# Rebalancing the first-norm and first-tile work across engines, skewing the two opening projections, and reordering the RWKV prep and fill steps

A Trainium2 kernel in raw Bass, reviewed for correctness before it was run.

## The reference

~~~python
import jax, jax.numpy as jnp
from jax import lax
import numpy as np
D_MODEL = 2048
BATCH = 1
SEQ = 512
DEPTH = 1
HEAD_DIM = 64
ATTN_HEADS = 16
ATTN_KV_HEADS = 4
ATTN_GROUP = ATTN_HEADS // ATTN_KV_HEADS
ATTN_WIDTH = ATTN_HEADS * HEAD_DIM
KV_WIDTH = ATTN_KV_HEADS * HEAD_DIM
WINDOW = 128
BLOCK = 128
RWKV_HEADS = 16
RWKV_HEAD_SIZE = 64
RWKV_WIDTH = RWKV_HEADS * RWKV_HEAD_SIZE
DECAY_RANK = 64
ICLR_RANK = 64
VRES_RANK = 32
GATE_RANK = 160
SHIFT_WIDTH = 3 * RWKV_WIDTH + DECAY_RANK + ICLR_RANK + GATE_RANK
FFN_HIDDEN = -(-8 * D_MODEL // (3 * 256)) * 256
IN_SPLITS = (ATTN_WIDTH, KV_WIDTH, KV_WIDTH, SHIFT_WIDTH, D_MODEL, D_MODEL)
N_IN = sum(IN_SPLITS)
NORM_EPS = 1e-5
LNX_EPS = 64e-5
kernel_name = 'hybrid_swa_sink_alibi_rwkv7_gated_swiglu'
def split_last(t, sizes):
    idx = np.cumsum(np.array(sizes))[:-1].tolist()
    return jnp.split(t, idx, axis=-1)
def rms_norm(x, g):
    x32 = x.astype(jnp.float32)
    y = x32 * lax.rsqrt(jnp.mean(x32 * x32, axis=-1, keepdims=True) + NORM_EPS)
    return (y * g.astype(jnp.float32)).astype(x.dtype)
def token_shift_mix(p, mu):
    prev = jnp.pad(p, ((0, 0), (1, 0), (0, 0)))[:, :-1]
    return p + (prev - p) * mu
def alibi_slopes():
    return jnp.exp2(-8.0 * jnp.arange(1, ATTN_HEADS + 1, dtype=jnp.float32) / ATTN_HEADS)
def sliding_window_attention(q, k, v, sinks):
    B, T, _ = q.shape
    nb = T // BLOCK
    qb = q.reshape(B, nb, BLOCK, ATTN_KV_HEADS, ATTN_GROUP, HEAD_DIM)
    kb = k.reshape(B, nb, BLOCK, ATTN_KV_HEADS, HEAD_DIM)
    vb = v.reshape(B, nb, BLOCK, ATTN_KV_HEADS, HEAD_DIM)
    def with_prev(t):
        prev = jnp.concatenate([jnp.zeros_like(t[:, :1]), t[:, :-1]], axis=1)
        return jnp.concatenate([prev, t], axis=2)
    kw, vw = with_prev(kb), with_prev(vb)
    s = jnp.einsum('bnqkgd,bnskd->bnkgqs', qb, kw).astype(jnp.float32) * (HEAD_DIM ** -0.5)
    qi = jnp.arange(BLOCK)[:, None]
    kj = jnp.arange(2 * BLOCK)[None, :]
    dist = BLOCK + qi - kj
    kpos = (jnp.arange(nb)[:, None] - 1) * BLOCK + jnp.arange(2 * BLOCK)[None, :]
    valid = ((dist >= 0) & (dist < WINDOW))[None] & (kpos >= 0)[:, None, :]
    slopes = alibi_slopes().reshape(ATTN_KV_HEADS, ATTN_GROUP)
    s = s - slopes[:, :, None, None] * dist.astype(jnp.float32)
    s = jnp.where(valid[None, :, None, None], s, -jnp.inf)
    sink = jnp.broadcast_to(sinks.astype(jnp.float32).reshape(ATTN_KV_HEADS, ATTN_GROUP, 1, 1),
                            s.shape[:-1] + (1,))
    p = jax.nn.softmax(jnp.concatenate([s, sink], axis=-1), axis=-1)[..., :-1]
    o = jnp.einsum('bnkgqs,bnskd->bnqkgd', p.astype(v.dtype), vw)
    return o.reshape(B, T, ATTN_WIDTH)
def rwkv7_time_mix(r, k, v, dw, da, dg, decay_up, decay_bias, iclr_up, iclr_bias, gate_up,
                   k_k, k_a, r_k, lnx_w, lnx_b):
    B, T, C = r.shape
    H, N = RWKV_HEADS, RWKV_HEAD_SIZE
    f32 = jnp.float32
    w_log = -jax.nn.softplus(-(decay_bias + jnp.tanh(dw) @ decay_up).astype(f32)) - 0.5
    decay = jnp.exp(-jnp.exp(w_log))
    a = jax.nn.sigmoid((iclr_bias + da @ iclr_up).astype(f32))
    g = jax.nn.sigmoid(dg) @ gate_up
    kk = (k * k_k).astype(f32).reshape(B, T, H, N)
    kk = kk / jnp.maximum(jnp.sqrt(jnp.sum(kk * kk, axis=-1, keepdims=True)), 1e-12)
    k_mod = k.astype(f32) * (1.0 + (a - 1.0) * k_a.astype(f32))
    def heads_tm(t):
        return t.astype(f32).reshape(B, T, H, N).transpose(1, 0, 2, 3)
    def step(S, inp):
        r_t, w_t, k_t, v_t, kk_t, a_t = inp
        sa = jnp.einsum('bhij,bhj->bhi', S, -kk_t)
        S = (S * w_t[:, :, None, :] + sa[..., None] * (kk_t * a_t)[:, :, None, :]
             + v_t[..., None] * k_t[:, :, None, :])
        return S, jnp.einsum('bhij,bhj->bhi', S, r_t)
    S0 = jnp.zeros((B, H, N, N), f32)
    _, y = lax.scan(step, S0, (heads_tm(r), heads_tm(decay), heads_tm(k_mod), heads_tm(v),
                               kk.transpose(1, 0, 2, 3), heads_tm(a)))
    y = y.transpose(1, 0, 2, 3)
    mean = jnp.mean(y, axis=-1, keepdims=True)
    var = jnp.mean(jnp.square(y - mean), axis=-1, keepdims=True)
    y = ((y - mean) * lax.rsqrt(var + LNX_EPS)).reshape(B, T, C)
    y = y * lnx_w.astype(f32) + lnx_b.astype(f32)
    r4 = r.astype(f32).reshape(B, T, H, N)
    bonus = jnp.sum(r4 * k_mod.reshape(B, T, H, N) * r_k.astype(f32), axis=-1, keepdims=True)
    y = y + (bonus * v.astype(f32).reshape(B, T, H, N)).reshape(B, T, C)
    return y.astype(r.dtype) * g
def setup_inputs(seed: int = 0) -> dict:
    key = jax.random.key(seed)
    ks = jax.random.split(key, 32)
    L, D, C = DEPTH, D_MODEL, RWKV_WIDTH
    def nrm(k, shape, scale):
        return jax.random.normal(k, shape, jnp.float32) * scale
    def uni(k, shape, lo, hi):
        return jax.random.uniform(k, shape, jnp.float32, lo, hi)
    return {
        'x': nrm(ks[0], (BATCH, SEQ, D), 1.0),
        'norm_mix': 1.0 + nrm(ks[1], (L, D), 0.02),
        'norm_ffn': 1.0 + nrm(ks[2], (L, D), 0.02),
        'norm_final': 1.0 + nrm(ks[3], (D,), 0.02),
        'w_in': nrm(ks[4], (L, D, N_IN), D ** -0.5),
        'attn_sinks': nrm(ks[5], (L, ATTN_HEADS), 0.5),
        'tshift_mix': uni(ks[6], (L, SHIFT_WIDTH), 0.0, 1.0),
        'decay_up': nrm(ks[7], (L, DECAY_RANK, C), 0.1 * DECAY_RANK ** -0.5),
        'decay_bias': uni(ks[8], (L, C), -5.0, 1.0),
        'iclr_up': nrm(ks[9], (L, ICLR_RANK, C), 0.1 * ICLR_RANK ** -0.5),
        'iclr_bias': nrm(ks[10], (L, C), 0.1),
        'gate_up': nrm(ks[11], (L, GATE_RANK, C), GATE_RANK ** -0.5),
        'k_k': 0.85 + nrm(ks[12], (L, C), 0.05),
        'k_a': 1.0 + nrm(ks[13], (L, C), 0.05),
        'r_k': nrm(ks[14], (L, RWKV_HEADS, RWKV_HEAD_SIZE), 0.1),
        'lnx_w': 1.0 + nrm(ks[15], (L, C), 0.02),
        'lnx_b': nrm(ks[16], (L, C), 0.02),
        'vres_down': nrm(ks[17], (L - 1, D, VRES_RANK), D ** -0.5),
        'vres_mix': uni(ks[18], (L - 1, VRES_RANK), 0.0, 1.0),
        'vres_up': nrm(ks[19], (L - 1, VRES_RANK, C), VRES_RANK ** -0.5),
        'vres_bias': 1.0 + nrm(ks[20], (L - 1, C), 0.1),
        'w_branch_attn': nrm(ks[21], (L, ATTN_WIDTH, D), ATTN_WIDTH ** -0.5),
        'w_branch_rwkv': nrm(ks[22], (L, C, D), C ** -0.5),
        'w_out': nrm(ks[23], (L, D, D), D ** -0.5),
        'ffn_gate': nrm(ks[24], (L, D, FFN_HIDDEN), D ** -0.5),
        'ffn_up': nrm(ks[25], (L, D, FFN_HIDDEN), D ** -0.5),
        'ffn_down': nrm(ks[26], (L, FFN_HIDDEN, D), FFN_HIDDEN ** -0.5),
    }
def reference(x, norm_mix, norm_ffn, norm_final, w_in, attn_sinks, tshift_mix, decay_up,
              decay_bias, iclr_up, iclr_bias, gate_up, k_k, k_a, r_k, lnx_w, lnx_b,
              vres_down, vres_mix, vres_up, vres_bias, w_branch_attn, w_branch_rwkv, w_out,
              ffn_gate, ffn_up, ffn_down):
    v_first = None
    for l in range(DEPTH):
        h = rms_norm(x, norm_mix[l])
        p = h @ w_in[l]
        q, k_att, v_att, rw, gate_a, gate_b = split_last(p, IN_SPLITS)
        rw = token_shift_mix(rw, tshift_mix[l])
        r, k, v, dw, da, dg = split_last(
            rw, (RWKV_WIDTH, RWKV_WIDTH, RWKV_WIDTH, DECAY_RANK, ICLR_RANK, GATE_RANK))
        if l == 0:
            v_first = v
        else:
            dv = token_shift_mix(h @ vres_down[l - 1], vres_mix[l - 1])
            v = v + (v_first - v) * jax.nn.sigmoid(vres_bias[l - 1] + dv @ vres_up[l - 1])
        y_attn = sliding_window_attention(q, k_att, v_att, attn_sinks[l])
        y_rwkv = rwkv7_time_mix(r, k, v, dw, da, dg, decay_up[l], decay_bias[l], iclr_up[l],
                                iclr_bias[l], gate_up[l], k_k[l], k_a[l], r_k[l],
                                lnx_w[l], lnx_b[l])
        merged = (jax.nn.sigmoid(gate_a) * (y_attn @ w_branch_attn[l])
                  + jax.nn.sigmoid(gate_b) * (y_rwkv @ w_branch_rwkv[l]))
        x = x + merged @ w_out[l]
        h = rms_norm(x, norm_ffn[l])
        x = x + (jax.nn.silu(h @ ffn_gate[l]) * (h @ ffn_up[l])) @ ffn_down[l]
    return rms_norm(x, norm_final)
_drawn_inputs = setup_inputs
def setup_inputs(seed=0):
    import zlib
    import numpy as np
    out = dict(_drawn_inputs(seed))
    spreads = {}
    factors = {'norm_mix': 4.288,
     'norm_ffn': 13.488,
     'norm_final': 25.405,
     'attn_sinks': 154.244,
     'decay_up': 22.786,
     'iclr_up': 4.41,
     'iclr_bias': 4.307,
     'k_k': 45.403,
     'k_a': 3.442,
     'lnx_w': 64.0,
     'lnx_b': 64.0}
    for name, (base, spread) in spreads.items():
        noise = np.random.default_rng([zlib.crc32(name.encode()), seed]).standard_normal(out[name].shape)
        drawn = base * np.exp(spread * noise) if base else spread * noise
        out[name] = __import__('jax').numpy.asarray(drawn.astype(out[name].dtype))
    for name, factor in factors.items():
        out[name] = (out[name] * factor).astype(out[name].dtype)
    return out
~~~

## The kernel before

This version passed the check below.

Parts that the change does not touch are left out, as marked.

~~~python
import math
from contextlib import ExitStack
import numpy as np
import concourse.bass as bass
from concourse import mybir
P = 128
D_MODEL, T_SEQ = 2048, 512
KD = D_MODEL // P
HEADS, HD = 16, 64
KV_HEADS = 4
GROUP = HEADS // KV_HEADS
WIDTH = HEADS * HD
KV_WIDTH = KV_HEADS * HD
PAIRS = WIDTH // P
BLOCK = 128
NB = T_SEQ // BLOCK
CHUNK = 64
CHUNKS = T_SEQ // CHUNK
LEVELS = 5
HALF = P // 2
LAMBDA = math.exp(-0.5)
DECAY_RANK, ICLR_RANK, GATE_RANK = 64, 64, 160
FFN_HIDDEN = -(-8 * D_MODEL // (3 * 256)) * 256
GROUPS_F = 4
FG = FFN_HIDDEN // P // GROUPS_F
NORM_EPS, LNX_EPS = 1e-5, 64e-5
SLOT = KD * P
DSLOT = FG * P
STAGES = KV_HEADS // 2
ATT_TILES = 2 + GROUP
LOW0 = STAGES * ATT_TILES
N_LOW = 3
RW0 = LOW0 + N_LOW
RW_TILES = 7
MERGE0 = RW0 + PAIRS * RW_TILES
OUT0 = MERGE0 + KD
FFN0 = OUT0 + KD
FGRP = 2 * FG + KD
C_MUK, C_MUR, C_MUV, C_DB, C_IB, C_KK, C_KA, C_RK, C_LW, C_LB = range(10)
NCST = 10
UNITS = 2 * NB
ATT_FILL = ({"scores": 8, "probs": 4}, {"scores": 4, "probs": 2})
FILL_TILE0 = (ATT_TILES, LOW0, RW0)
for _g in range(STAGES):
    assert UNITS * sum(ATT_FILL[_g].values()) == (FILL_TILE0[_g + 1] - FILL_TILE0[_g]) * KD
FILL = {"prep": 4, "solve": 2, "level_a": 2, "level_b": 1, "rhs": 2, "u": 2, "state": 1,
        "y": 1, "center": 2}
assert (FILL["prep"] + FILL["solve"] + LEVELS * (FILL["level_a"] + FILL["level_b"])
        + CHUNKS * (FILL["rhs"] + FILL["u"] + FILL["state"]) + FILL["y"] + FILL["center"]) == 4 * KD
def index(i, per, off):
    return i * per + off, off % 2, i * (per // 2) + off // 2
def ffn_index(g, i, off):
    off += FFN0
    return g * FGRP + i * 2 + off, off % 2, g * (FGRP // 2) + i + off // 2
class Arena:
    def __init__(self, nc, at):
        self.nc, self.at = nc, at
# ... lines 58 to 62 left out
def build_layer(nc, xT, w_slots, w_ups, w_gu, w_down, norms, pair_cst, low_mu,
                sinks, consts, scan_lq, level_masks, att_cst, out):
    f32, f32r, u8 = mybir.dt.float32, mybir.dt.float32r, mybir.dt.uint8
    ALU, ACT = mybir.AluOpType, mybir.ActivationFunctionType
    AX = mybir.AxisListType.X
    MUL, ADD, SUB = ALU.mult, ALU.add, ALU.subtract
    V, A, PE = nc.vector, nc.scalar, nc.tensor
    gates_dram = nc.dram_tensor("gates_dram", (4 * PAIRS, P, T_SEQ), f32, kind="Internal").ap()
    y_dram = nc.dram_tensor("y_dram", (2 * PAIRS, P, T_SEQ), f32, kind="Internal").ap()
    x2_dram = nc.dram_tensor("x2_dram", (KD, P, T_SEQ), f32, kind="Internal").ap()
# ... lines 73 to 78 left out
    cst = keep("cst", [5, P])
    ident, ones, head_ones, head_mean, head_center = (cst[:, i, :] for i in range(5))
    norm_g = keep("norm_g", [3, KD])
    front = Arena(nc, keep.at)
    low = [front(f"low{i}", [T_SEQ]) for i in range(3)]
    lowmu = front("lowmu", [3])
    rstd1 = front("rstd1", [T_SEQ])
    proj = front("proj", [T_SEQ + 1])
    tmp1 = front("tmp1", [T_SEQ])
    ups = [front(f"ups{i}", [3, P]) for i in range(2)]
    start = Arena(nc, front.at)
    X = start("X", [KD, T_SEQ])
    sq = [start(f"sq{i}", [T_SEQ]) for i in range(4)]
    sqacc1 = start("sqacc1", [T_SEQ])
    qkv = Arena(nc, front.at)
    qT = [qkv(f"qT{g}", [GROUP, T_SEQ]) for g in range(STAGES)]
    kT = [qkv(f"kT{g}", [BLOCK + T_SEQ]) for g in range(STAGES)]
    vT = [qkv(f"vT{g}", [T_SEQ]) for g in range(STAGES)]
    vtok = [qkv(f"vtok{g}", [NB + 1, P]) for g in range(STAGES)]
    assert qkv.at <= start.at
    att = Arena(nc, start.at)
    probs = [att(f"probs{i}", [GROUP, 2 * BLOCK]) for i in range(2)]
    pT = att("pT", [2, T_SEQ])
# ... lines 102 to 123 left out
    Y = rw("Y", [2, NB, P])
# ... lines 125 to 129 left out
    S, SA = rw("S", [P]), rw("SA", [P])
# ... lines 131 to 150 left out
    assert ffn.at <= merged_end
    assert max(rw.at, att.at, back.at, late.at, fend.at) <= nc.sbuf_usable_end
    with ExitStack() as ctx:
        def sem(name):
            return ctx.enter_context(nc.semaphore(name))
        dense = [ctx.enter_context(nc.psum_tensor(f"dense{i}", [P, T_SEQ], f32)) for i in range(2)]
        R = [ctx.enter_context(nc.psum_tensor(f"work{i}", [P, T_SEQ], f32)) for i in range(6)]
        RA, RB = (R[3], R[5]), (R[4], R[0])
        raw_loaded = [sem(f"raw_loaded{s}") for s in range(2)]
        hi_ready, lo_ready = sem("hi_ready"), sem("lo_ready")
        tile_done = sem("tile_done")
        evacuated = sem("evacuated")
        cst_loaded, att_loaded, rw_loaded = sem("cst_loaded"), sem("att_loaded"), sem("rw_loaded")
        norms_loaded = sem("norms_loaded")
        x_loaded = [sem(f"x_loaded{g}") for g in range(KD // 2)]
        sq_ready, sq_used, ss_done = sem("sq_ready"), sem("sq_used"), sem("ss_done")
        ms_ready, rms_ready = sem("ms_ready"), sem("rms_ready")
        h_hi_ready, h_lo_ready = sem("h_hi_ready"), sem("h_lo_ready")
        low_ready, shifted = sem("low_ready"), sem("shifted")
        zeroed = sem("zeroed")
        vt_done, vtok_ready = sem("vt_done"), sem("vtok_ready")
        scores_done, stats_ready, exp_done = sem("scores_done"), sem("stats_ready"), sem("exp_done")
        probs_ready, pt_done, pt_read = sem("probs_ready"), sem("pt_done"), sem("pt_read")
        pv_done, pv_read = sem("pv_done"), sem("pv_read")
        yatt_stored = sem("yatt_stored")
        ups_loaded = [sem(f"ups_loaded{s}") for s in range(2)]
        cp_ready, ups_done, up_read = sem("cp_ready"), sem("ups_done"), sem("up_read")
        cum_ready, exps_ready = sem("cum_ready"), sem("exps_ready")
        ksq_ready, kn_done, kn_read, kn_root = (
            sem("ksq_ready"), sem("kn_done"), sem("kn_read"), sem("kn_root"))
# ... lines 181 to 212 left out
        fin_ready, fsq_ready, out_ready, out_stored = (
            sem("fin_ready"), sem("fsq_ready"), sem("out_ready"), sem("out_stored"))
        def by_block(ap):
            return ap.rearrange("p (t n) -> p t n", t=NB)
        def R_half(bank):
            return bank[:, 0:NB * HALF].rearrange("p (t n) -> p t n", t=NB)
        def second_halves(ap, level):
            dims = "p t" if len(ap.shape) == 3 else "p"
            split = ap.rearrange(f"{dims} (g two n) -> {dims} g two n", two=2, n=2 << level)
            return split[:, :, :, 1, :] if len(ap.shape) == 3 else split[:, :, 1, :]
        def wide(ap, n):
            return ap.unsqueeze(1).to_broadcast([P, n, ap.shape[-1]])
        def tile_of(buf, m):
            return buf[:, m, :] if isinstance(m, int) else buf[:, bass.ds(m, 1), :].rearrange(
                "p a n -> p (a n)")
        class Fill:
            def __init__(self, step, counts=FILL):
                self.pos, self.step, self.counts = 0, step, counts
            def __call__(self, place):
# ... lines 232 to 236 left out
        def _(sp):
            def load(ix, src=None, cols=SLOT):
                n, s, _ = ix
                src = w_slots[n] if src is None else src
                if not (isinstance(n, int) and n < 2):
                    sp.wait_ge(lo_ready, n - 1)
                sp.dma_start(raw[s][:, 0:cols], src).then_inc(raw_loaded[s], 16)
            sp.dma_start(norm_g[:], norms).then_inc(norms_loaded, 16)
            for g in range(KD // 2):
# ... lines 246 to 326 left out
                             resid[:, 4 * g:4 * g + 4, :]).then_inc(out_stored, 16)
            sp.wait_ge(out_stored, 64)
        @block.gpsimd
        def _(pool):
            def low_part(ix, cols=SLOT):
                n, s, _ = ix
                pool.wait_ge(hi_ready, n + 1)
                nc.gpsimd.tensor_tensor(wlo[s][:, 0:cols], raw[s][:, 0:cols],
                                        whi[s][:, 0:cols].bitcast(f32), SUB).then_inc(lo_ready, 1)
            low_part(index(0, 2, 0))
            low_part(index(0, 2, 1))
            nc.gpsimd.memset(sqacc1[:], 0.0)
            for k in range(KD):
                pool.wait_ge(sq_ready, k + 1)
                nc.gpsimd.drain()
                nc.gpsimd.tensor_tensor(sqacc1[:], sqacc1[:], sq[k % 4][:], ADD).then_inc(sq_used, 1)
            low_part(index(0, 2, 2))
            with pool.Fori(1, FFN0 // 2) as i:
                for u in range(2):
                    low_part(index(i, 2, 1 + u))
            with pool.Fori(0, GROUPS_F) as g:
                with pool.Fori(0, FG) as t:
                    for u in range(2):
                        low_part(ffn_index(g, t, u))
                with pool.Fori(0, KD // 2) as i:
                    for u in range(2):
                        low_part(ffn_index(g, i, 2 * FG + u), DSLOT)
        @block.scalar
        def _(act):
# ... lines 356 to 360 left out
            for s in range(2):
                act.sem_inc(gate_stored[s], 16)
                act.sem_inc(x2_stored[s], 16)
            def copy(dst, src, scale=1.0):
                return A.activation(dst, src, ACT.Copy, scale=scale)
            def split(ix, cols=SLOT):
                n, s, h = ix
                act.wait_ge(raw_loaded[s], h * 16 + 16)
                if not (isinstance(n, int) and n < 2):
                    act.wait_ge(tile_done, n - 1)
                copy(whi[s][:, 0:cols], raw[s][:, 0:cols]).then_inc(hi_ready, 1)
            act.wait_ge(norms_loaded, 16)
            for k in range(KD):
                act.wait_ge(x_loaded[k // 2], 16)
                copy(H_hi[:, k, :], X[:, k, :], norm_g[:, 0, k:k + 1]).then_inc(h_hi_ready, 1)
                if k == 1:
                    split(index(0, 2, 0))
                    split(index(0, 2, 1))
                if k >= 4:
                    act.wait_ge(sq_used, k - 3)
                A.activation(sq[k % 4][:], X[:, k, :], ACT.Square).then_inc(sq_ready, 1)
            act.wait_ge(tile_done, 1)
            copy(kT[0][:, BLOCK:BLOCK + T_SEQ], dense[0][:]).then_inc(evacuated, 1)
            act.wait_ge(tile_done, 2)
            copy(vT[0][:], dense[1][:]).then_inc(evacuated, 1)
            for n in range(ATT_TILES):
                split(index(0, 2, n + 2))
                if n == 0:
                    act.wait_ge(ms_ready, 1)
                    A.activation(rstd1[:], rstd1[:], ACT.Sqrt).then_inc(rms_ready, 1)
            for g in range(STAGES):
                def next_tile(tile, k):
                    if k == KD - 1:
                        split(index(0, 2, FILL_TILE0[g] + tile + 2))
                fill = Fill(next_tile, ATT_FILL[g])
                def exps(w):
# ... lines 397 to 403 left out
                act.wait_ge(zeroed, 2)
                copy(vtok[g][:, 1:NB + 1, :], by_block(R[0][:])).then_inc(vtok_ready, 1)
                exps(0)
                for w in range(UNITS):
                    e, b = w // NB, w % NB
                    W = g * UNITS + w
# ... lines 410 to 422 left out
                act.dma_start(y_dram[g * GROUP:(g + 1) * GROUP].rearrange("k p t -> p k t"),
                              yatt[g][:]).then_inc(yatt_stored, 16)
            act.wait_ge(shifted, N_LOW)
            A.activation(low[0][0:DECAY_RANK, :], low[0][0:DECAY_RANK, :], ACT.Tanh)
            A.activation(low[1][:], low[1][:], ACT.Sigmoid)
            A.activation(low[2][:], low[2][:], ACT.Sigmoid).then_inc(low_ready, 1)
            act.wait_ge(rw_loaded, 48)
            with act.Fori(0, PAIRS // 2) as i:
                for u in range(2):
# ... lines 432 to 455 left out
                    act.wait_ge(cum_ready, p + 1)
                    A.activation(a_in[:], csum[:], ACT.Exp, scale=-LAMBDA)
                    A.activation(zq[:, :, 0, :], zq[:, :, 0, :], ACT.Exp, scale=-LAMBDA)
                    A.activation(grow[:], csum[:], ACT.Exp, scale=LAMBDA).then_inc(exps_ready, 1)
                    front_tile(1)
                    act.wait_ge(kn_read, p + 1)
                    A.activation(tmp1[:], tmp1[:], ACT.Sqrt).then_inc(kn_root, 1)
                    front_tile(2)
                    fill("prep")
                    for bank, dst, count in ((R[1], btok, 1), (R[2], ktok, 2), (R[0], vtk, 3)):
                        act.wait_ge(tok_done, p * 3 + count)
                        copy(dst[:], by_block(bank[:])).then_inc(tok_read, 1)
                    for e in range(2):
                        act.wait_ge(ln_done, p * 2 + e + 1)
                        copy(Ln[:, e], by_block(R[1 + e][:])).then_inc(ln_read, 1)
                    fill("solve")
                    act.wait_ge(lv_done, p + 1)
                    copy(lv[:], by_block(R[1][:])).then_inc(lv_read, 1)
                    for level in range(LEVELS):
                        for e in range(2):
                            act.wait_ge(x_done, p * (2 * LEVELS) + 2 * level + e + 1)
                            copy(Xi[:, e], by_block(RA[e][:])).then_inc(x_read, 1)
                            act.wait_ge(w1_done, p * (2 * LEVELS) + 2 * level + e + 1)
                            copy(W1[:, e], R_half(RB[e])).then_inc(w1_read, 1)
                        fill("level_a")
                        fill("level_b")
                    for n in range(CHUNKS):
                        t, lo = n // 2, CHUNK * (n % 2)
                        if n + 1 < CHUNKS:
                            end = n * CHUNK + CHUNK - 1
                            act.wait_ge(s_ready, p * CHUNKS + n + 1)
                            copy(SA[:], S[:], a_in[:, end:end + 1]).then_inc(sa_ready, 1)
                        fill("rhs")
                        act.wait_ge(m2_done, p * CHUNKS + n + 1)
                        copy(utok[lo:lo + CHUNK, t, :], R[3][lo:lo + CHUNK, 0:P]).then_inc(u_ready, 1)
                        fill("u")
                        fill("state")
                    act.wait_ge(y_done, p + 1)
                    copy(csum[:], R[5][:]).then_inc(y_ready, 1)
                    fill("y")
                    act.wait_ge(cen_done, p + 1)
                    copy(kkbuf[:], R[0][:])
                    A.activation(tmp1[:], R[0][:], ACT.Square).then_inc(cen_read, 1)
                    fill("center")
                    act.wait_ge(var_read, p + 2)
                    A.activation(tmp2[:], tmp2[:], ACT.Sqrt).then_inc(var_root, 1)
                    act.wait_ge(y_fin, p + 1)
                    act.dma_start(y_dram[p + PAIRS], bonus[:]).then_inc(y_stored, 16)
# ... lines 504 to 558 left out
        def _(dve):
            dve.sem_inc(var_read, 1)
            dve.sem_inc(bank_read, 2)
            dve.sem_inc(acc_ready, 1)
            def fence():
                V.drain()
            V.memset(proj[:, 0:1], 0.0)
            V.drain().then_inc(zeroed, 1)
            dve.wait_ge(norms_loaded, 16)
            for k in range(KD):
                dve.wait_ge(h_hi_ready, k + 1)
                V.scalar_tensor_tensor(H_lo[:, k, :], X[:, k, :], norm_g[:, 0, k:k + 1],
                                       H_hi[:, k, :].bitcast(f32), MUL, SUB).then_inc(h_lo_ready, 1)
            dve.wait_ge(ss_done, 1)
            V.tensor_scalar(rstd1[:], R[0][:], 1.0 / D_MODEL, NORM_EPS, MUL, ADD).then_inc(ms_ready, 1)
            for g in range(STAGES):
                V.memset(kT[g][:, 0:BLOCK], 0.0)
                V.memset(vtok[g][:, 0, :], 0.0)
            V.drain().then_inc(zeroed, 1)
            dve.wait_ge(rms_ready, 1)
            V.reciprocal(rstd1[:], rstd1[:])
            fence()
            dve.wait_ge(evacuated, 4)
            V.tensor_tensor(kT[0][:, BLOCK:BLOCK + T_SEQ], kT[0][:, BLOCK:BLOCK + T_SEQ], rstd1[:], MUL)
            V.tensor_tensor(vT[0][:], vT[0][:], rstd1[:], MUL)
            def evacuate(dst, n, s):
                dve.wait_ge(tile_done, n + 1)
                V.tensor_tensor(dst, rstd1[:], dense[s][:], MUL).then_inc(evacuated, 1)
            def evacuate_qkv(g, j):
                n = g * ATT_TILES + j
                if j == 0:
                    evacuate(kT[g][:, BLOCK:BLOCK + T_SEQ], n, n % 2)
                elif j == 1:
                    evacuate(vT[g][:], n, n % 2)
                else:
                    dve.wait_ge(tile_done, n + 1)
                    V.scalar_tensor_tensor(qT[g][:, j - 2, :], dense[n % 2][:], HD ** -0.5, rstd1[:],
                                           MUL, MUL).then_inc(evacuated, 1)
            def shift(dst, mu):
                fence()
                cur, prev = proj[:, 1:T_SEQ + 1], proj[:, 0:T_SEQ]
                V.tensor_tensor(tmp1[:], prev, cur, SUB)
                fence()
                V.scalar_tensor_tensor(dst, tmp1[:], mu, cur, MUL, ADD).then_inc(shifted, 1)
            for j in range(2, ATT_TILES):
                evacuate_qkv(0, j)
            dve.wait_ge(att_loaded, 48)
            for g in range(STAGES):
                def next_tile(tile, k):
                    if k < KD - 1:
                        return
                    if g + 1 < STAGES:
                        evacuate_qkv(g + 1, tile)
                    else:
                        evacuate(proj[:, 1:T_SEQ + 1], LOW0 + tile, tile % 2)
                        shift(low[tile][:], lowmu[:, tile:tile + 1])
                fill = Fill(next_tile, ATT_FILL[g])
                def stats(w):
                    e, b = w // NB, w % NB
                    W = g * UNITS + w
# ... lines 619 to 634 left out
                    V.tensor_scalar(negmax[s][:], rowmax[s][:], -1.0, None, MUL)
                    V.tensor_tensor(sinkexp[s][:], sinks_e, rowmax[s][:], SUB).then_inc(stats_ready, 1)
                def normalise(w):
                    s = w % 2
# ... lines 639 to 659 left out
            with dve.Fori(0, PAIRS // 2) as i:
                for u in range(2):
# ... lines 662 to 675 left out
                    evacuate(proj[:, 1:T_SEQ + 1], n0, s0)
                    shift(kbuf[:], col(C_MUK))
                    fence()
                    V.tensor_scalar(kkbuf[:], kbuf[:], col(C_KK), None, MUL)
                    fence()
                    V.tensor_tensor(tmp1[:], kkbuf[:], kkbuf[:], MUL).then_inc(ksq_ready, 1)
                    dve.wait_ge(up_read, p * 3 + 3)
                    V.tensor_tensor_scan(csum[:], scan_mask, grow[:], 0.0, MUL, ADD)
                    fence()
                    V.tensor_tensor(zn, by_block(csum[:]), by_block(grow[:]), SUB).then_inc(cum_ready, 1)
                    V.tensor_scalar(tmp2[:], icl[:], 1.0, col(C_KA), SUB, MUL)
                    fence()
                    V.scalar_tensor_tensor(kbuf[:], tmp2[:], 1.0, kbuf[:], ADD, MUL)
                    evacuate(proj[:, 1:T_SEQ + 1], n0 + 1, 1 - s0)
                    dve.wait_ge(kn_done, p + 1)
                    V.tensor_scalar(tmp1[:], R[3][:], 1e-24, None, ALU.max).then_inc(kn_read, 1)
                    dve.wait_ge(kn_root, p + 1)
                    V.reciprocal(tmp2[:], tmp1[:])
                    fence()
                    V.scalar_tensor_tensor(kkbuf[:], kkbuf[:], -1.0, tmp2[:], MUL, MUL)
                    fence()
                    dve.wait_ge(exps_ready, p + 1)
                    V.tensor_tensor(zn, zn, by_block(kkbuf[:]), MUL)
                    V.scalar_tensor_tensor(tmp1[:], icl[:], -1.0, kkbuf[:], MUL, MUL)
                    V.tensor_tensor(kap[:], kbuf[:], grow[:], MUL)
                    fence()
                    V.tensor_tensor(icl[:], tmp1[:], grow[:], MUL)
                    fence()
                    shift(rbuf[:], col(C_MUR))
                    fence()
                    V.tensor_tensor(q, by_block(rbuf[:]), by_block(a_in[:]), MUL)
                    V.scalar_tensor_tensor(tmp2[:], rbuf[:], col(C_RK), kbuf[:], MUL, MUL
                                           ).then_inc(prep_ready, 1)
                    V.tensor_copy(Y[:].rearrange("p e t n -> p (e t) n"), wide(ident, 2 * NB))
                    fence()
                    evacuate(proj[:, 1:T_SEQ + 1], n0 + 2, s0)
                    shift(vbuf[:], col(C_MUV))
                    fence()
                    dve.wait_ge(bonus_done, p + 1)
                    dve.wait_ge(y_stored, p * 16 + 16)
                    V.tensor_tensor(bonus[:], vbuf[:], R[3][:], MUL).then_inc(bonus_read, 1)
                    fill("prep")
                    for t in range(NB):
                        for e in range(2):
                            bank = ((R[3], R[4]), (R[5], R[0]))[e][t % 2]
                            dve.wait_ge(g_done, p * (2 * NB) + 2 * t + e + 1)
                            V.tensor_tensor(lq[:, e, t].rearrange("p a b -> p (a b)"),
                                            bank[:, P:4 * P], lq_mask, MUL)
                            V.copy_predicated(Y[:, e, t, :], masks[:, 0:P], bank[:, 0:P]
                                              ).then_inc(g_read, 1)
                    fill("solve")
                    for level in range(LEVELS):
                        fill("level_a")
                        for e in range(2):
                            dve.wait_ge(p2_done, p * (2 * LEVELS) + 2 * level + e + 1)
                            dve.sem_inc(p2_seen, 1)
                            mask = masks[:, P + level * HALF:P + (level + 1) * HALF]
# ... lines 733 to 739 left out
                    for n in range(CHUNKS):
# ... lines 741 to 744 left out
                        V.tensor_tensor(rhs[lo:lo + CHUNK, t, :], lv[lo:lo + CHUNK, t, :],
                                        R[2][lo:lo + CHUNK, 0:P], ADD).then_inc(rhs_ready, 1)
                        if n:
                            fill("u")
# ... lines 749 to 761 left out
                    dve.wait_ge(var_done, p + 1)
                    V.tensor_scalar(tmp2[:], R[1][:], LNX_EPS, None, ADD).then_inc(var_read, 1)
                    dve.wait_ge(var_root, p + 1)
                    V.reciprocal(tmp1[:], tmp2[:])
# ... lines 766 to 771 left out
                    fence()
                    V.tensor_tensor(bonus[:], kkbuf[:], gbuf[:], MUL).then_inc(y_fin, 1)
            for h in range(PAIRS):
                dve.wait_ge(yb_hi, h + 1)
                V.tensor_tensor(H_lo[:, 2 * h:2 * h + 2, :], ystage[h % 2][:],
                                H_hi[:, 2 * h:2 * h + 2, :].bitcast(f32), SUB).then_inc(yb_lo, 1)
            with dve.Fori(0, KD // 2) as i:
                for u in range(2):
# ... lines 780 to 786 left out
                    fence()
                    V.tensor_tensor(mrg[u][:], mrg[u][:], mtmp[:], ADD).then_inc(mrg_ready, 1)
                    dve.wait_ge(m_hi_ready, m + 1)
                    V.tensor_tensor(tile_of(M_lo, m), mrg[u][:], tile_of(M_hi, m).bitcast(f32), SUB
                                    ).then_inc(m_lo_ready, 1)
            V.memset(sqacc[:], 0.0)
            with dve.Fori(0, KD // 2) as i:
                for u in range(2):
# ... lines 795 to 798 left out
                    dve.wait_ge(tile_done, m + OUT0 + 1)
                    V.tensor_tensor(x2[u][:], xin[u][:], bank[:], ADD).then_inc(bank_read, 1)
                    V.drain().then_inc(x2_ready, 1)
                    dve.wait_ge(x2sq_ready, m + 1)
                    V.tensor_tensor(sqacc[:], sqacc[:], sqx[:], ADD).then_inc(acc_ready, 1)
                    dve.wait_ge(x2_hi, m + 1)
                    V.scalar_tensor_tensor(tile_of(H_lo, m), x2[u][:], norm_g[:, 1, bass.ds(m, 1)],
                                           tile_of(H_hi, m).bitcast(f32), MUL, SUB
                                           ).then_inc(x2_lo, 1)
            dve.wait_ge(ss2_done, 1)
            V.tensor_scalar(rstd[:], R[2][:], 1.0 / D_MODEL, NORM_EPS, MUL, ADD).then_inc(ms2_ready, 1)
            dve.wait_ge(rms2_ready, 1)
            V.reciprocal(rstd[:], rstd[:])
            fence()
            def hidden_tiles(g):
                with dve.Fori(0, FG) as t:
                    n, s, _ = ffn_index(g, t, 0)
                    hn = g * FG + t
                    dve.wait_ge(tile_done, n + 1)
                    V.tensor_tensor(gate_n[:], rstd[:], dense[s][:], MUL).then_inc(bank_read, 1)
                    V.drain().then_inc(gate_n_ready, 1)
                    dve.wait_ge(tile_done, n + 2)
                    V.tensor_tensor(hid[:], rstd[:], dense[1 - s][:], MUL).then_inc(bank_read, 1)
                    fence()
                    dve.wait_ge(silu_ready, hn + 1)
# ... lines 824 to 842 left out
            with dve.Fori(0, KD // 2) as i:
                for u in range(2):
# ... lines 845 to 847 left out
                    dve.wait_ge(fsq_ready, m + 1)
                    V.tensor_tensor(facc[:], facc[:], fsq[:], ADD).then_inc(acc_ready, 1)
            dve.wait_ge(ss2_done, 2)
            V.tensor_scalar(rstd[:], R[2][:], 1.0 / D_MODEL, NORM_EPS, MUL, ADD).then_inc(ms2_ready, 1)
            dve.wait_ge(rms2_ready, 2)
            V.reciprocal(rstd[:], rstd[:])
# ... lines 854 to 858 left out
        def _(pe):
            pe.sem_inc(pt_done, 2)
            pe.sem_inc(pv_done, 1)
            pe.sem_inc(ups_done, 2)
            def steps(s, bank, ks, first, last, hi=H_hi, lo=H_lo, w0=0):
                for k in ks:
                    wk = slice((k - w0) * P, (k - w0 + 1) * P)
                    PE.matmul(bank[:], whi[s][:, wk], hi[:, k, :], start=(k == first), stop=False)
                    PE.matmul(bank[:], whi[s][:, wk], lo[:, k, :], start=False, stop=False)
                    done = PE.matmul(bank[:], wlo[s][:, wk], hi[:, k, :], start=False, stop=(k == last))
                return done
            def front_tile(ix):
                n, s, _ = ix
                pe.wait_ge(lo_ready, n + 1)
                pe.wait_ge(evacuated, n + 1)
                steps(s, dense[s], range(KD), 0, KD - 1).then_inc(tile_done, 1)
            for k in range(KD):
                pe.wait_ge(h_lo_ready, k + 1)
                for s in range(2):
                    if k == 0:
                        pe.wait_ge(lo_ready, s + 1)
                    done = steps(s, dense[s], [k], 0, KD - 1)
                    if k == KD - 1:
                        done.then_inc(tile_done, 1)
            pe.wait_ge(cst_loaded, 16)
            pe.wait_ge(sq_used, KD)
            PE.matmul(R[0][:], ones, sqacc1[:], start=True, stop=True).then_inc(ss_done, 1)
            for n in range(2, ATT_TILES):
                front_tile(index(0, 2, n))
            pe.wait_ge(zeroed, 2)
            for g in range(STAGES):
                def next_tile(tile, k):
                    n, s, _ = index(0, 2, FILL_TILE0[g] + tile)
                    if k == 0:
                        pe.wait_ge(lo_ready, n + 1)
                        pe.wait_ge(evacuated, n + 1)
                    done = steps(s, dense[s], [k], 0, KD - 1)
                    if k == KD - 1:
                        done.then_inc(tile_done, 1)
# ... lines 898 to 914 left out
                for w in range(UNITS):
                    e, b = w // NB, w % NB
                    W = g * UNITS + w
# ... lines 918 to 937 left out
            with pe.Fori(0, PAIRS // 2) as i:
                for u in range(2):
# ... lines 940 to 943 left out
                    def gate_step(tile, k):
                        n, s, _ = tile_ix(3 + tile)
                        if k == 0:
                            pe.wait_ge(lo_ready, n + 1)
                            pe.wait_ge(evacuated, n + 1)
                        done = steps(s, dense[s], [k], 0, KD - 1)
# ... lines 950 to 966 left out
                    pe.wait_ge(ksq_ready, p + 1)
                    PE.matmul(R[3][:], head_ones, tmp1[:], start=True, stop=True).then_inc(kn_done, 1)
                    front_tile(tile_ix(2))
                    fill("prep")
                    pe.wait_ge(prep_ready, p + 1)
                    PE.matmul(R[3][:], head_ones, tmp2[:], start=True, stop=True).then_inc(bonus_done, 1)
                    for bank, src in ((R[1], icl), (R[2], kap), (R[0], vbuf)):
                        if src is vbuf:
                            pe.wait_ge(shifted, p * 3 + N_LOW + 3)
                        for t in range(NB):
                            done = PE.transpose(bank[:, t * P:(t + 1) * P], src[:, t * P:(t + 1) * P],
                                                ident)
                        done.then_inc(tok_done, 1)
                    pe.wait_ge(bonus_read, p + 1)
                    pe.wait_ge(tok_read, p * 3 + 3)
                    for t in range(NB):
                        for e in range(2):
                            w = 2 * t + e
                            bank = ((R[3], R[4]), (R[5], R[0]))[e][t % 2]
                            if w >= 4:
                                pe.wait_ge(g_read, p * (2 * NB) + w - 3)
                            tok = slice(t * P, (t + 1) * P)
                            both = zq[heads[e], t].rearrange("p a n -> p (a n)")
                            PE.matmul(bank[:, 0:2 * P], icl[heads[e], tok], both, start=True, stop=True)
                            PE.matmul(bank[:, 2 * P:4 * P], kap[heads[e], tok], both,
                                      start=True, stop=True).then_inc(g_done, 1)
                    for e in range(2):
                        for t in range(NB):
# ... lines 995 to 1007 left out
                    for level in range(LEVELS):
# ... lines 1009 to 1028 left out
                        fill("level_b")
                    pe.wait_ge(p2_read, (p + 1) * (2 * LEVELS))
                    for n in range(CHUNKS):
                        t, lo = n // 2, CHUNK * (n % 2)
# ... lines 1033 to 1046 left out
                        if n + 1 < CHUNKS:
                            PE.matmul(R[4][:, 0:P], btok[here, t, :], utok[here, t, :],
                                      start=True, stop=False)
                            PE.matmul(R[4][:, 0:P], ktok[here, t, :], vtk[here, t, :],
                                      start=False, stop=True).then_inc(m3_done, 1)
                        if n % 2:
                            for e in range(2):
# ... lines 1054 to 1062 left out
                    pe.wait_ge(y_ready, p + 1)
                    PE.matmul(R[0][:], head_center, csum[:], start=True, stop=True).then_inc(cen_done, 1)
                    fill("center")
                    pe.wait_ge(cen_read, p + 2)
                    PE.matmul(R[1][:], head_mean, tmp1[:], start=True, stop=True).then_inc(var_done, 1)
            pe.wait_ge(evacuated, MERGE0 + 2)
            pe.wait_ge(cen_read, PAIRS + 1)
            pe.wait_ge(var_read, PAIRS + 1)
            def merge_tile(i, u, first):
                n, s, _ = index(i, 2, MERGE0 + u)
                a_bank, b_bank = (dense[1], dense[0]) if u == 0 else (R[0], R[1])
                pe.wait_ge(lo_ready, n + 1)
                if not first:
                    pe.wait_ge(merge_read, n - MERGE0 - 1)
# ... lines 1077 to 1085 left out
            with pe.Fori(1, KD // 2) as i:
                for u in range(2):
                    merge_tile(i, u, False)
            def later_tile(ix, ks=KD, hi=H_hi, lo=H_lo):
                n, s, _ = ix
                pe.wait_ge(lo_ready, n + 1)
                pe.wait_ge(bank_read, n - OUT0 + 1)
                steps(s, dense[s], range(ks), 0, ks - 1, hi, lo).then_inc(tile_done, 1)
            pe.wait_ge(m_lo_ready, KD)
            with pe.Fori(0, KD // 2) as i:
                for u in range(2):
                    later_tile(index(i, 2, OUT0 + u), KD, M_hi, M_lo)
            pe.wait_ge(x2_lo, KD)
            PE.matmul(R[2][:], ones, sqacc[:], start=True, stop=True).then_inc(ss2_done, 1)
            with pe.Fori(0, GROUPS_F) as g:
                with pe.Fori(0, FG) as t:
                    for u in range(2):
                        later_tile(ffn_index(g, t, u))
                for u in range(2):
                    n, s, _ = ffn_index(g, 0, 2 * FG + u)
                    if u == 0:
                        pe.wait_ge(lo_ready, n + 1)
                        pe.wait_ge(bank_read, n - OUT0 + 1)
                        steps(s, dense[s], range(FG - 1), 0, FG - 1, G_hi, G_lo)
                        pe.wait_ge(g_lo_ready, g * FG + FG)
                        steps(s, dense[s], [FG - 1], 0, FG - 1, G_hi, G_lo).then_inc(tile_done, 1)
                    else:
                        later_tile((n, s, None), FG, G_hi, G_lo)
# ... lines 1114 to 1116 left out
            pe.wait_ge(acc_ready, 2 * KD + 1)
            PE.matmul(R[2][:], ones, facc[:], start=True, stop=True).then_inc(ss2_done, 1)
def _tiles(w):
    k, n = w.shape
# ... lines 1121 to 1145 left out
def kernel(**inputs):
# ... lines 1147 to 1195 left out
    args = {n: nc.dram_tensor(n, v.shape, mybir.dt.from_np(v.dtype), kind="ExternalInput").ap()
            for n, v in arrays.items()}
    out = nc.dram_tensor("out", (KD, P, T_SEQ), mybir.dt.float32, kind="ExternalOutput").ap()
# ... lines 1199 to 1202 left out
~~~

## The change

The change shortens the opening of the kernel and the prep section of each RWKV pair. At the start, VectorE takes the low half of weight tile 0 and the even squares, GpSimd keeps tile 1 and the odd squares, and TensorE runs tile 1 four k-steps behind tile 0 so that it need not wait for both weight splits. In the RWKV prep, `kap`, the `rbuf` shift and `q` are computed while the key norm is in flight, with `csum` as scratch. Part of the filler matmul work moves behind the token transposes, and ScalarE's chunk-loop fills move behind the critical `utok` copy.

~~~diff
--- before.py
+++ after.py
@@ -42,11 +42,11 @@
 ATT_FILL = ({"scores": 8, "probs": 4}, {"scores": 4, "probs": 2})
 FILL_TILE0 = (ATT_TILES, LOW0, RW0)
 for _g in range(STAGES):
     assert UNITS * sum(ATT_FILL[_g].values()) == (FILL_TILE0[_g + 1] - FILL_TILE0[_g]) * KD
-FILL = {"prep": 4, "solve": 2, "level_a": 2, "level_b": 1, "rhs": 2, "u": 2, "state": 1,
+FILL = {"prep": 2, "tok": 2, "solve": 2, "level_a": 2, "level_b": 1, "rhs": 2, "u": 2, "state": 1,
         "y": 1, "center": 2}
-assert (FILL["prep"] + FILL["solve"] + LEVELS * (FILL["level_a"] + FILL["level_b"])
+assert (FILL["prep"] + FILL["tok"] + FILL["solve"] + LEVELS * (FILL["level_a"] + FILL["level_b"])
         + CHUNKS * (FILL["rhs"] + FILL["u"] + FILL["state"]) + FILL["y"] + FILL["center"]) == 4 * KD
 def index(i, per, off):
     return i * per + off, off % 2, i * (per // 2) + off // 2
 def ffn_index(g, i, off):
@@ -88,9 +88,9 @@
     ups = [front(f"ups{i}", [3, P]) for i in range(2)]
     start = Arena(nc, front.at)
     X = start("X", [KD, T_SEQ])
     sq = [start(f"sq{i}", [T_SEQ]) for i in range(4)]
-    sqacc1 = start("sqacc1", [T_SEQ])
+    sqsum = [start(f"sqsum{i}", [T_SEQ]) for i in range(2)]
     qkv = Arena(nc, front.at)
     qT = [qkv(f"qT{g}", [GROUP, T_SEQ]) for g in range(STAGES)]
     kT = [qkv(f"kT{g}", [BLOCK + T_SEQ]) for g in range(STAGES)]
     vT = [qkv(f"vT{g}", [T_SEQ]) for g in range(STAGES)]
@@ -162,9 +162,10 @@
         evacuated = sem("evacuated")
         cst_loaded, att_loaded, rw_loaded = sem("cst_loaded"), sem("att_loaded"), sem("rw_loaded")
         norms_loaded = sem("norms_loaded")
         x_loaded = [sem(f"x_loaded{g}") for g in range(KD // 2)]
-        sq_ready, sq_used, ss_done = sem("sq_ready"), sem("sq_used"), sem("ss_done")
+        sq_ready, ss_done = sem("sq_ready"), sem("ss_done")
+        sq_used = [sem("sq_used_even"), sem("sq_used_odd")]
         ms_ready, rms_ready = sem("ms_ready"), sem("rms_ready")
         h_hi_ready, h_lo_ready = sem("h_hi_ready"), sem("h_lo_ready")
         low_ready, shifted = sem("low_ready"), sem("shifted")
         zeroed = sem("zeroed")
@@ -332,15 +333,15 @@
                 n, s, _ = ix
                 pool.wait_ge(hi_ready, n + 1)
                 nc.gpsimd.tensor_tensor(wlo[s][:, 0:cols], raw[s][:, 0:cols],
                                         whi[s][:, 0:cols].bitcast(f32), SUB).then_inc(lo_ready, 1)
-            low_part(index(0, 2, 0))
             low_part(index(0, 2, 1))
-            nc.gpsimd.memset(sqacc1[:], 0.0)
-            for k in range(KD):
+            nc.gpsimd.memset(sqsum[1][:], 0.0)
+            for k in range(1, KD, 2):
                 pool.wait_ge(sq_ready, k + 1)
                 nc.gpsimd.drain()
-                nc.gpsimd.tensor_tensor(sqacc1[:], sqacc1[:], sq[k % 4][:], ADD).then_inc(sq_used, 1)
+                nc.gpsimd.tensor_tensor(sqsum[1][:], sqsum[1][:], sq[k % 4][:], ADD
+                                        ).then_inc(sq_used[1], 1)
             low_part(index(0, 2, 2))
             with pool.Fori(1, FFN0 // 2) as i:
                 for u in range(2):
                     low_part(index(i, 2, 1 + u))
@@ -369,17 +370,24 @@
                 if not (isinstance(n, int) and n < 2):
                     act.wait_ge(tile_done, n - 1)
                 copy(whi[s][:, 0:cols], raw[s][:, 0:cols]).then_inc(hi_ready, 1)
             act.wait_ge(norms_loaded, 16)
-            for k in range(KD):
+            def hi_part(k):
                 act.wait_ge(x_loaded[k // 2], 16)
                 copy(H_hi[:, k, :], X[:, k, :], norm_g[:, 0, k:k + 1]).then_inc(h_hi_ready, 1)
-                if k == 1:
-                    split(index(0, 2, 0))
-                    split(index(0, 2, 1))
+            def square(k):
                 if k >= 4:
-                    act.wait_ge(sq_used, k - 3)
+                    act.wait_ge(sq_used[k % 2], k // 2 - 1)
                 A.activation(sq[k % 4][:], X[:, k, :], ACT.Square).then_inc(sq_ready, 1)
+            hi_part(0)
+            hi_part(1)
+            split(index(0, 2, 0))
+            square(0)
+            square(1)
+            split(index(0, 2, 1))
+            for k in range(2, KD):
+                hi_part(k)
+                square(k)
             act.wait_ge(tile_done, 1)
             copy(kT[0][:, BLOCK:BLOCK + T_SEQ], dense[0][:]).then_inc(evacuated, 1)
             act.wait_ge(tile_done, 2)
             copy(vT[0][:], dense[1][:]).then_inc(evacuated, 1)
@@ -464,8 +472,9 @@
                     fill("prep")
                     for bank, dst, count in ((R[1], btok, 1), (R[2], ktok, 2), (R[0], vtk, 3)):
                         act.wait_ge(tok_done, p * 3 + count)
                         copy(dst[:], by_block(bank[:])).then_inc(tok_read, 1)
+                    fill("tok")
                     for e in range(2):
                         act.wait_ge(ln_done, p * 2 + e + 1)
                         copy(Ln[:, e], by_block(R[1 + e][:])).then_inc(ln_read, 1)
                     fill("solve")
@@ -484,13 +493,16 @@
                         if n + 1 < CHUNKS:
                             end = n * CHUNK + CHUNK - 1
                             act.wait_ge(s_ready, p * CHUNKS + n + 1)
                             copy(SA[:], S[:], a_in[:, end:end + 1]).then_inc(sa_ready, 1)
-                        fill("rhs")
                         act.wait_ge(m2_done, p * CHUNKS + n + 1)
                         copy(utok[lo:lo + CHUNK, t, :], R[3][lo:lo + CHUNK, 0:P]).then_inc(u_ready, 1)
-                        fill("u")
-                        fill("state")
+                        if n:
+                            fill("u")
+                            fill("state")
+                        fill("rhs")
+                    fill("u")
+                    fill("state")
                     act.wait_ge(y_done, p + 1)
                     copy(csum[:], R[5][:]).then_inc(y_ready, 1)
                     fill("y")
                     act.wait_ge(cen_done, p + 1)
@@ -564,12 +576,22 @@
                 V.drain()
             V.memset(proj[:, 0:1], 0.0)
             V.drain().then_inc(zeroed, 1)
             dve.wait_ge(norms_loaded, 16)
+            V.memset(sqsum[0][:], 0.0)
             for k in range(KD):
                 dve.wait_ge(h_hi_ready, k + 1)
                 V.scalar_tensor_tensor(H_lo[:, k, :], X[:, k, :], norm_g[:, 0, k:k + 1],
                                        H_hi[:, k, :].bitcast(f32), MUL, SUB).then_inc(h_lo_ready, 1)
+                if k == 1:
+                    dve.wait_ge(hi_ready, 1)
+                    V.tensor_tensor(wlo[0][:], raw[0][:], whi[0][:].bitcast(f32), SUB
+                                    ).then_inc(lo_ready, 1)
+                if k % 2:
+                    dve.wait_ge(sq_ready, k)
+                    fence()
+                    V.tensor_tensor(sqsum[0][:], sqsum[0][:], sq[(k - 1) % 4][:], ADD
+                                    ).then_inc(sq_used[0], 1)
             dve.wait_ge(ss_done, 1)
             V.tensor_scalar(rstd1[:], R[0][:], 1.0 / D_MODEL, NORM_EPS, MUL, ADD).then_inc(ms_ready, 1)
             for g in range(STAGES):
                 V.memset(kT[g][:, 0:BLOCK], 0.0)
@@ -593,14 +615,14 @@
                 else:
                     dve.wait_ge(tile_done, n + 1)
                     V.scalar_tensor_tensor(qT[g][:, j - 2, :], dense[n % 2][:], HD ** -0.5, rstd1[:],
                                            MUL, MUL).then_inc(evacuated, 1)
-            def shift(dst, mu):
+            def shift(dst, mu, scratch=tmp1):
                 fence()
                 cur, prev = proj[:, 1:T_SEQ + 1], proj[:, 0:T_SEQ]
-                V.tensor_tensor(tmp1[:], prev, cur, SUB)
+                V.tensor_tensor(scratch[:], prev, cur, SUB)
                 fence()
-                V.scalar_tensor_tensor(dst, tmp1[:], mu, cur, MUL, ADD).then_inc(shifted, 1)
+                V.scalar_tensor_tensor(dst, scratch[:], mu, cur, MUL, ADD).then_inc(shifted, 1)
             for j in range(2, ATT_TILES):
                 evacuate_qkv(0, j)
             dve.wait_ge(att_loaded, 48)
             for g in range(STAGES):
@@ -685,37 +707,36 @@
                     V.tensor_tensor(zn, by_block(csum[:]), by_block(grow[:]), SUB).then_inc(cum_ready, 1)
                     V.tensor_scalar(tmp2[:], icl[:], 1.0, col(C_KA), SUB, MUL)
                     fence()
                     V.scalar_tensor_tensor(kbuf[:], tmp2[:], 1.0, kbuf[:], ADD, MUL)
+                    fence()
+                    dve.wait_ge(exps_ready, p + 1)
+                    V.tensor_tensor(kap[:], kbuf[:], grow[:], MUL)
                     evacuate(proj[:, 1:T_SEQ + 1], n0 + 1, 1 - s0)
+                    shift(rbuf[:], col(C_MUR), csum)
                     dve.wait_ge(kn_done, p + 1)
                     V.tensor_scalar(tmp1[:], R[3][:], 1e-24, None, ALU.max).then_inc(kn_read, 1)
+                    fence()
+                    V.tensor_tensor(q, by_block(rbuf[:]), by_block(a_in[:]), MUL)
+                    V.scalar_tensor_tensor(tmp2[:], rbuf[:], col(C_RK), kbuf[:], MUL, MUL)
                     dve.wait_ge(kn_root, p + 1)
-                    V.reciprocal(tmp2[:], tmp1[:])
-                    fence()
-                    V.scalar_tensor_tensor(kkbuf[:], kkbuf[:], -1.0, tmp2[:], MUL, MUL)
-                    fence()
-                    dve.wait_ge(exps_ready, p + 1)
+                    V.reciprocal(tmp1[:], tmp1[:])
+                    fence()
+                    V.scalar_tensor_tensor(kkbuf[:], kkbuf[:], -1.0, tmp1[:], MUL, MUL)
+                    fence()
                     V.tensor_tensor(zn, zn, by_block(kkbuf[:]), MUL)
                     V.scalar_tensor_tensor(tmp1[:], icl[:], -1.0, kkbuf[:], MUL, MUL)
-                    V.tensor_tensor(kap[:], kbuf[:], grow[:], MUL)
-                    fence()
-                    V.tensor_tensor(icl[:], tmp1[:], grow[:], MUL)
-                    fence()
-                    shift(rbuf[:], col(C_MUR))
-                    fence()
-                    V.tensor_tensor(q, by_block(rbuf[:]), by_block(a_in[:]), MUL)
-                    V.scalar_tensor_tensor(tmp2[:], rbuf[:], col(C_RK), kbuf[:], MUL, MUL
-                                           ).then_inc(prep_ready, 1)
-                    V.tensor_copy(Y[:].rearrange("p e t n -> p (e t) n"), wide(ident, 2 * NB))
-                    fence()
+                    fence()
+                    V.tensor_tensor(icl[:], tmp1[:], grow[:], MUL).then_inc(prep_ready, 1)
                     evacuate(proj[:, 1:T_SEQ + 1], n0 + 2, s0)
                     shift(vbuf[:], col(C_MUV))
+                    V.tensor_copy(Y[:].rearrange("p e t n -> p (e t) n"), wide(ident, 2 * NB))
                     fence()
                     dve.wait_ge(bonus_done, p + 1)
                     dve.wait_ge(y_stored, p * 16 + 16)
                     V.tensor_tensor(bonus[:], vbuf[:], R[3][:], MUL).then_inc(bonus_read, 1)
                     fill("prep")
+                    fill("tok")
                     for t in range(NB):
                         for e in range(2):
                             bank = ((R[3], R[4]), (R[5], R[0]))[e][t % 2]
                             dve.wait_ge(g_done, p * (2 * NB) + 2 * t + e + 1)
@@ -871,19 +892,25 @@
                 n, s, _ = ix
                 pe.wait_ge(lo_ready, n + 1)
                 pe.wait_ge(evacuated, n + 1)
                 steps(s, dense[s], range(KD), 0, KD - 1).then_inc(tile_done, 1)
-            for k in range(KD):
-                pe.wait_ge(h_lo_ready, k + 1)
-                for s in range(2):
-                    if k == 0:
+            lag = 4
+            for k in range(KD + lag):
+                for s, ks in ((1, k - lag), (0, k)):
+                    if not 0 <= ks < KD:
+                        continue
+                    if ks == 0:
                         pe.wait_ge(lo_ready, s + 1)
-                    done = steps(s, dense[s], [k], 0, KD - 1)
-                    if k == KD - 1:
+                    if s == 0:
+                        pe.wait_ge(h_lo_ready, ks + 1)
+                    done = steps(s, dense[s], [ks], 0, KD - 1)
+                    if ks == KD - 1:
                         done.then_inc(tile_done, 1)
             pe.wait_ge(cst_loaded, 16)
-            pe.wait_ge(sq_used, KD)
-            PE.matmul(R[0][:], ones, sqacc1[:], start=True, stop=True).then_inc(ss_done, 1)
+            for j in range(2):
+                pe.wait_ge(sq_used[j], KD // 2)
+                done = PE.matmul(R[0][:], ones, sqsum[j][:], start=(j == 0), stop=(j == 1))
+            done.then_inc(ss_done, 1)
             for n in range(2, ATT_TILES):
                 front_tile(index(0, 2, n))
             pe.wait_ge(zeroed, 2)
             for g in range(STAGES):
@@ -976,8 +1003,9 @@
                         for t in range(NB):
                             done = PE.transpose(bank[:, t * P:(t + 1) * P], src[:, t * P:(t + 1) * P],
                                                 ident)
                         done.then_inc(tok_done, 1)
+                    fill("tok")
                     pe.wait_ge(bonus_read, p + 1)
                     pe.wait_ge(tok_read, p * 3 + 3)
                     for t in range(NB):
                         for e in range(2):
~~~

## The check

The check is the build for the chip, then a run in the instruction-level simulator with its race detector on. The run must end, and the outputs must be finite and agree with the reference within bounds. The ways it can end:

A. it passes
B. a data race: two accesses to the same memory (SBUF, PSUM or DRAM) that nothing orders, a PSUM bank conflict among them
C. a semaphore race: a wait that different increments can meet, or an increment or clear that is not ordered with a wait and can change what the wait sees
D. deadlock or hang: instructions wait on each other for ever, whether the build finds the cycle, the simulator stops, or the run times out
E. NaN or inf turns up in an output or on the way
F. wrong values: finite, but they differ from the reference by more than the check allows
G. a read of memory that was never written or still holds another tile's data, or an access out of bounds
H. the build refuses the kernel: no space, an operand or instruction that the hardware rules do not allow, or a check of the builder such as low-precision accumulation
I. the chip stops the program with an error

## The review, before the run

**lo_ready (least trust).** Before, GpSimd made every increment, in order, so the value n+1 meant that `wlo[n % 2]` was written for tile n. Now VectorE makes one increment after `V.tensor_tensor(wlo[0][:], raw[0][:], ...)`. GpSimd makes another in `low_part(index(0, 2, 1))`.

Their gates are `dve.wait_ge(hi_ready, 1)` and `pool.wait_ge(hi_ready, n + 1)`, which is 2 here. Both gates are met by ScalarE. Between the two splits ScalarE runs only `square(0)` and `square(1)`; k < 4, so neither waits. `split` skips `tile_done` for n < 2. No path leads from VectorE's increment to GpSimd's.

Two waits for the value 1 depend on which increment came first:
- TensorE, with s = 0 and ks = 0, does `pe.wait_ge(lo_ready, s + 1)` and then reads `wlo[0]`.
- SP, for tile 2, does `sp.wait_ge(lo_ready, n - 1)` and then overwrites `raw[0]`, which VectorE reads to form `wlo[0]`.

GpSimd's increment for tile 1 could satisfy either wait while VectorE is still working.

By time the expected order holds. VectorE needs about 2.2 µs for 2048 columns after split 0. ScalarE needs about 3 µs for two squares and split 1 before GpSimd may start. Values should therefore be right, but only by speed. A detector that judges by ordering should object at the first wait. `sq_used` was given one semaphore per engine; `lo_ready` was not. Wait 2 (tile 1) needs both increments and is sound. The third increment is ordered through `tile_done` and `hi_ready`.

**Squares.** Even squares 0 to 14 give eight VectorE increments; odd ones give eight from GpSimd. TensorE waits for `KD // 2` = 8 on each. `sq_used[k % 2] >= k // 2 - 1` at k = 4 and 5 asks for 1, the release of squares 0 and 1. `sq_ready >= k` at odd k covers square k-1. `fence()` separates the memset and each successive add. Safe.

**Opening deadlock.** VectorE at k = 1 needs two `hi_part`s and split 0, all of which ScalarE does before any wait on `sq_used`. GpSimd needs only split 1 before its odd adds. No cycle.

**Skewed tiles.** `dense[0]` and `dense[1]` are separate banks. Tile 0 ends at k = 15 and tile 1 at k = 19, so `tile_done` keeps its order. `h_lo_ready` for tile 1's step was waited for four steps earlier. Tile 0's completion also implies that VectorE has finished reading X before `kT[0]` reuses its space.

**SBUF.** One more `[T_SEQ]` tile moves the attention arena by 2 KiB per partition. The assertion against `sbuf_usable_end` guards it, but the full layout is not shown.

**RWKV prep.** `tmp1` is still read by TensorE until `kn_done`, so the `rbuf` shift uses `csum`. ScalarE's reads of `csum` end at `exps_ready`, which VectorE now waits for earlier. `reciprocal` works in place on `tmp1`, leaving `tmp2` for the bonus product. `prep_ready` sits on the `icl` write; fences precede it, so `kap`, `q`, `zn` and `tmp2` are complete. `R[3]` was read before `kn_read`. `exps_ready` depends on nothing after `cum_ready`, so the earlier wait cannot cycle. `Y` is set before the fence that precedes `copy_predicated`.

**Fills.** 4 + 2 + 15 + 40 + 1 + 2 = 64 = 4·KD. "prep" plus "tok" is still four steps, all within gate tile 3, so no tile boundary crosses `bonus_read`. ScalarE's order remains rhs, u, state per chunk. It is delayed by less than a chunk or so, against the roughly 17 steps between a tile's end and the start of the tile two later. No deadlock seen.

**Numerics.** The square sum is now two fp32 partial sums added in PSUM, which is harmless.

A 14%, B 8%, C 69%, D 3%, E 1%, F 2%, G 1%, H 2%, I 0%.
Forecast: C.

## The result

The version failed with a semaphore race.

~~~text
SemaphoreRace: Pool (I-622) increments semaphore 103:lo_ready from 1 to 2 and is not ordered after SP (I-173)'s wait for it >= 1, which can be met by DVE (I-2032) (incremented it to 1) and also by this update: on hardware the wait may pass after either.
~~~

## The repair

A later version passed the same check. Against the failing version:

~~~diff
--- before.py
+++ after.py
@@ -328,18 +328,19 @@
                              resid[:, 4 * g:4 * g + 4, :]).then_inc(out_stored, 16)
             sp.wait_ge(out_stored, 64)
         @block.gpsimd
         def _(pool):
             def low_part(ix, cols=SLOT):
                 n, s, _ = ix
                 pool.wait_ge(hi_ready, n + 1)
                 nc.gpsimd.tensor_tensor(wlo[s][:, 0:cols], raw[s][:, 0:cols],
                                         whi[s][:, 0:cols].bitcast(f32), SUB).then_inc(lo_ready, 1)
+            pool.wait_ge(lo_ready, 1)
             low_part(index(0, 2, 1))
             nc.gpsimd.memset(sqsum[1][:], 0.0)
             for k in range(1, KD, 2):
                 pool.wait_ge(sq_ready, k + 1)
                 nc.gpsimd.drain()
                 nc.gpsimd.tensor_tensor(sqsum[1][:], sqsum[1][:], sq[k % 4][:], ADD
                                         ).then_inc(sq_used[1], 1)
             low_part(index(0, 2, 2))
             with pool.Fori(1, FFN0 // 2) as i:
~~~

## Why

**The fault.** Before the change, GpSimd made every increment of `lo_ready`, in program order: tile 0, tile 1, tile 2 and so on. A wait for 1 therefore meant that tile 0's low half was written.

The change moves tile 0's low half to VectorE, with `V.tensor_tensor(wlo[0][:], raw[0][:], whi[0][:].bitcast(f32), SUB).then_inc(lo_ready, 1)`. GpSimd now begins with `low_part(index(0, 2, 1))`. Both engines increment the same counter.

Their gates do not order them:
- VectorE waits for `hi_ready` >= 1 and, at k = 1, for `h_hi_ready` >= 2.
- GpSimd waits for `hi_ready` >= 2, from `pool.wait_ge(hi_ready, n + 1)` with n = 1.

ScalarE meets all of these. Between its two splits it runs only `square(0)` and `square(1)`, which do not wait because k < 4, so it never waits for VectorE there. Either increment may come first.

**The message.** `load` on SP does `sp.wait_ge(lo_ready, n - 1)`. The value 1 belongs to n = 2, the load that writes `raw[0]` again. In the run, VectorE raised the counter from 0 to 1 and GpSimd from 1 to 2. GpSimd's update was not ordered after SP's wait for 1. Nor did anything place it after VectorE's update, so it could have made that 1 itself. That is what the tool reports: the wait can be met by DVE "and also by this update".

If GpSimd came first, SP could overwrite `raw[0]` while VectorE still read it. TensorE's `pe.wait_ge(lo_ready, s + 1)` with s = 0 has the same weakness. It could let a matmul read `wlo[0]` before it is written. The message does not name that wait.

Waits for 2 were sound, since they need both increments. The third increment is GpSimd's next one, after its own earlier one. It is gated on `hi_ready` >= 3, which needs `split` for tile 2 to pass `tile_done` >= 1. Tile 0's last step on TensorE comes after TensorE's wait for `lo_ready` >= 2 at k = 4.

**The repair.** One line, `pool.wait_ge(lo_ready, 1)`, stands before GpSimd's first `low_part`. GpSimd's increment can now happen only after VectorE's. The step from 0 to 1 is always VectorE's, and the step from 1 to 2 always GpSimd's. A wait for 1 again means that `wlo[0]` is written and `raw[0]` has been read.

This cures the fault for SP and TensorE alike and does not merely silence the check, because the order is now enforced by a wait. The wait adds no cycle. VectorE's increment depends on the loads, on ScalarE's first two `hi_part` calls and on its first split, none of which waits for GpSimd.

The repair changes nothing else. The skewed opening tiles, the split square sums, the RWKV prep order and the moved fills passed the same check as written, so none of them fails it by itself.

**Not settled.** The message does not tell why SP's wait was reported rather than TensorE's. A separate semaphore for VectorE's increment, as `sq_used` has, would need new waits on SP and TensorE (not run). What the added wait costs in time is not shown.

## On a chip

It could do harm: if GpSimd's increment came first, SP's load could overwrite `raw[0]` under VectorE's read, and TensorE could multiply by an unwritten `wlo[0]`, giving wrong values. By the times in the Trainium skill's page "GPSIMD Engine Reference" (2293 ns on VectorE against 4497 ns on GpSimd for a 2048-column fp32 two-tensor add) and GpSimd's later gate, VectorE would normally be first, as it was in the simulated run. This rests on the code and that page; no chip run is shown.

## The review in hindsight

The review forecast C and named the cause. The deciding step was to ask who makes each increment of `lo_ready` now that two engines do, and to follow both gates back to ScalarE: "No path leads from VectorE's increment to GpSimd's."

It then listed the two waits for the value 1, with the SP wait for tile 2 among them, and that is the wait the tool reported. It placed TensorE's wait first in the list, but did not rest the forecast on which of the two would be reported.

It also kept speed apart from order. It judged that VectorE would finish first and still called the wait a race. The message bears this out, since DVE did increment the counter to 1 in that run. Its finding that waits for 2 and the third increment are sound agrees with the repair, which leaves them alone. The areas it closed as safe passed unchanged in the later version.

## What to carry to other kernels

When work that feeds a counting semaphore is moved to another engine, list every increment with its engine and ask, for each waited value, which increments could have produced it. A value below the total of unordered increments from two engines need not tell whose work is done; a wait for the full total does so if no further increment can arrive before those counted, which has to be checked too. Either make the second engine wait for the first one's increment before its own, or give each engine its own semaphore, as was done here for `sq_used`, and then check every wait against the new counts. A comfortable margin in time is not an order.
